# A change to a kernel

A Trainium2 kernel in raw Bass. Each change is traced through the code before it is run; then its result is given, and at the end why.

## The inputs

From the reference program:

~~~python
D_MODEL = 1024
BATCH = 1
SEQ = 2048
DEPTH = 1
DEC_BATCH = 1
DEC_SEQ = 64
PAST_LEN = 1024
CHUNK = 64
A_HEADS = 6
A_HEAD_DIM = 64
A_WIDTH = A_HEADS * A_HEAD_DIM
A_PAST_CHUNKS = 8
A_PAST_ROWS = A_PAST_CHUNKS * CHUNK
A_BAND = A_PAST_ROWS + CHUNK
A_REL_MIN = -(CHUNK - 1)
A_REL_MAX = 128
A_REL_SIZE = A_REL_MAX - A_REL_MIN + 1
ATT_SCALE = A_HEAD_DIM ** -0.5
B_HEADS = 6
B_HEAD_DIM = 64
B_WIDTH = B_HEADS * B_HEAD_DIM
B_GROUPS = 2
B_HPG = B_HEADS // B_GROUPS
B_STATE = 128
B_CONV = 4
B_CONV_DIM = B_WIDTH + 2 * B_GROUPS * B_STATE
SSD_CHUNK = 128
C_GROUPS = 4
C_GROUP_DIM = 64
C_WIDTH = C_GROUPS * C_GROUP_DIM
C_CHUNK = 128
D_MIX = A_WIDTH + B_WIDTH + C_WIDTH
IN_SIZES = (A_WIDTH, A_WIDTH, A_WIDTH, B_WIDTH, B_CONV_DIM, B_HEADS, C_WIDTH, C_WIDTH)
N_IN = 3 * A_WIDTH + B_WIDTH + B_CONV_DIM + B_HEADS + 2 * C_WIDTH
D_FF = 2816
FFN_CONV = 3
DN_ALPHA = (2 * DEPTH) ** 0.25
DN_BETA = (8 * DEPTH) ** -0.25
LN_EPS = 1e-5
RMS_EPS = 1e-5
~~~

The reference program's inputs, by name, type and shape:

~~~text
x_prompt: float32 [1, 2048, 1024]
x_sample: float32 [1, 64, 1024]
cache_attn_k: float32 [1, 1, 512, 6, 64]
cache_attn_v: float32 [1, 1, 512, 6, 64]
state_ssm: float32 [1, 1, 6, 64, 128]
state_ssm_conv: float32 [1, 1, 3, 896]
state_ffn_conv: float32 [1, 1, 2, 5632]
ln_in_g: float32 [1024]
ln_in_b: float32 [1024]
w_in: float32 [1, 1024, 2950]
attn_rel_bias: float32 [1, 6, 192]
ssm_conv_w: float32 [1, 4, 896]
ssm_conv_b: float32 [1, 896]
ssm_dt_bias: float32 [1, 6]
ssm_a_log: float32 [1, 6]
ssm_d: float32 [1, 6]
gmlp_w: float32 [1, 4, 128, 128]
gmlp_b: float32 [1, 4, 128]
mix_norm_g: float32 [1, 1024]
w_out: float32 [1, 1024, 1024]
ln1_g: float32 [1, 1024]
ln1_b: float32 [1, 1024]
ffn_w_in: float32 [1, 1024, 5632]
ffn_conv_w: float32 [1, 3, 5632]
ffn_conv_b: float32 [1, 5632]
ffn_w_out: float32 [1, 2816, 1024]
ln2_g: float32 [1, 1024]
ln2_b: float32 [1, 1024]
~~~

## The kernel

This version passes the check below. Parts that the changes do not touch are left out, as marked.

~~~python
from contextlib import ExitStack
import concourse.bass as bass
from concourse import mybir
F32 = mybir.dt.float32
F32R = mybir.dt.float32r
ALU = mybir.AluOpType
ACT = mybir.ActivationFunctionType
AX_X = mybir.AxisListType.X
P = 128
D = 1024
KD = D // P
SEQ = 2048
NSMP = 64
ROWS = SEQ + NSMP
NT = SEQ // P
CACHE = 512
HEADS = 6
HD = 64
AW = HEADS * HD
STATE = 128
XBC = AW + 4 * STATE
NXBC = XBC // P
CW = 256
# ... lines 24 to 34 left out
def wait_if(eng, sem, value):
    if not isinstance(value, int) or value > 0:
        eng.wait_ge(sem, value)
def alone(eng):
    eng.nop(nofuse=True)
def tile_rows(t):
    if isinstance(t, int):
        return slice(t * P, t * P + (NSMP if t == NT else P))
    return bass.ds(t * P, P)
def n_rows(t):
    return NSMP if isinstance(t, int) and t == NT else P
# ... lines 46 to 48 left out
    def sb(self, name, shape, dt=F32):
        return self.ctx.enter_context(self.nc.sbuf_tensor(f"{self.stage}_{name}", shape, dt))
    def ps(self, name, shape):
        return self.ctx.enter_context(self.nc.psum_tensor(f"{self.stage}_{name}", shape, F32))
    def sem(self, name):
        return self.nc.alloc_semaphore(f"{self.stage}_{name}")
# ... lines 55 to 65 left out
def project_rows(nc, d):
    with nc.cleanup_on_exit(), ExitStack() as ctx:
        m = Place(nc, ctx, "pr")
        cols = [(V0, 512), (V0 + 512, 256), (G0, CW), (DT0, HEADS + CW)]
# ... lines 70 to 72 left out
        w_hi, w_lo = m.sb("w_hi", [P, KD, NW], F32R), m.sb("w_lo", [P, KD, NW], F32R)
# ... lines 74 to 79 stand in the diff
        v_out, z_out = m.sb("v_out", [P, 2, AW]), m.sb("z_out", [P, 2, AW])
        uv_out, dt_out = m.sb("uv_out", [P, 2, 2 * CW]), m.sb("dt_out", [P, 2, 8])
        ps_y, ps_t = m.ps("ps_y", [P, 2, 3, 512]), m.ps("ps_t", [P, KD, P])
# ... lines 83 to 86 left out
        x_loaded = [m.sem("x_loaded0"), m.sem("x_loaded1")]
# ... lines 88 to 94 stand in the diff
        y_stored = [m.sem("y_stored0"), m.sem("y_stored1")]
        def half(t):
# ... lines 97 to 105 left out
        with nc.Block() as block:
            @block.sync
            def _(sp):
                sp.dma_start(x[:, 0, :], d["x_prompt"][0:P, :]).then_inc(first_x_loaded, 16)
                for k in range(KD):
                    if k == 1:
                        sp.dma_start(g_bc[:], bc_row(d["ln_in_g"], D)).then_inc(gb_loaded, 16)
                        sp.dma_start(b_bc[:], bc_row(d["ln_in_b"], D)).then_inc(gb_loaded, 16)
                    for (c, n), a in zip(cols, at):
                        sp.dma_start(w_raw[:, k, a:a + n], d["w_in"][k * P:(k + 1) * P, c:c + n]).then_inc(w_loaded[k], 16)
                def step(t, p, i):
                    n = n_rows(t)
# ... lines 118 to 129 stand in the diff
                    sp.dma_start(d["dt_rows"][tile_rows(t), :], dt_out[:n, p, :HEADS]).then_inc(y_stored[p], 16)
                    sp.wait_ge(act_out_done, t + 1)
                    alone(sp)
                    sp.dma_start(d["z_rows"][tile_rows(t), :], z_out[:n, p, :]).then_inc(y_stored[p], 16)
                    sp.dma_start(d["uv_rows"][tile_rows(t), :], uv_out[:n, p, :]).then_inc(y_stored[p], 16)
# ... lines 135 to 141 stand in the diff
                make_identity(pool, ident, zero_done, ident_done)
                def load_x(t, p):
                    if isinstance(t, int) and t == NT:
                        pool.dma_start(x[:NSMP, p, :], d["x_sample"]).then_inc(x_loaded[p], 16)
                    else:
                        pool.dma_start(x[:, p, :], d["x_prompt"][tile_rows(t), :]).then_inc(x_loaded[p], 16)
# ... lines 148 to 156 left out
            def _(act):
                def weights_hi(ks):
                    for k in ks:
                        act.wait_ge(w_loaded[k], 64)
                        act.copy(w_hi[:, k, :], w_raw[:, k, :]).then_inc(w_hi_done, 1)
# ... lines 162 to 165 left out
                def hi(t, p, i):
# ... lines 167 to 175 stand in the diff
                weights_hi(range(3, 5))
                root(1)
                weights_hi(range(5, KD))
                def step(t, p, i):
# ... lines 180 to 184 left out
                    act.wait_ge(y_done, t + 1)
# ... lines 186 to 195 left out
            def _(dve):
# ... lines 197 to 201 left out
                def norm(t, p, i):
# ... lines 203 to 220 left out
                    if not (isinstance(t, int) and t < 2):
                        dve.wait_ge(xr_stored[p], 16 * i)
                        dve.wait_ge(t_done, t - 1)
                    dve.scalar_tensor_tensor(out=xr[:n, p, :], in0=x[:n, p, :], scalar=mv[:n, 0:1], in1=g_bc[:n, :],
                                             op0=ALU.subtract, op1=ALU.mult).then_inc(xg_done, 1)
                    dve.wait_ge(xg_done, t + 1)
                    dve.scalar_tensor_tensor(out=xr[:n, p, :], in0=xr[:n, p, :], scalar=rs[:n, :], in1=b_bc[:n, :],
                                             op0=ALU.mult, op1=ALU.add).then_inc(xr_done, 1)
                def lo(t, p):
                    n = n_rows(t)
                    dve.wait_ge(hi_done, t + 1)
                    dve.tensor_tensor(xt_lo[:, p, :, :n], ps_t[:, :, :n], xt_hi[:, p, :, :n].bitcast(F32),
                                      ALU.subtract).then_inc(lo_done, 1)
                norm(0, 0, 0)
                weights_lo(range(0, 3))
                lo(0, 0)
# ... lines 237 to 239 left out
                def step(t, p, i):
# ... lines 241 to 245 left out
                    dve.wait_ge(y_done, t + 1)
# ... lines 247 to 253 left out
            def _(pe):
                pe.wait_ge(ident_done, 1)
                def turn(t, p):
# ... lines 257 to 262 stand in the diff
                turn(0, 0)
                def step(t, p, i):
# ... lines 265 to 268 left out
                    pe.wait_ge(lo_done, t + 1)
# ... lines 270 to 287 left out
                    last.then_inc(y_done, 1)
                tiles(pe, step)
def project_features(nc, d):
    with nc.cleanup_on_exit(), ExitStack() as ctx:
        m = Place(nc, ctx, "pf")
        GN = 304
        NG = ROWS // GN
        TAIL = SEQ - NG * GN
        NM = (2 * AW + XBC) // P
        NQK = 2 * AW // P
# ... lines 298 to 303 stand in the diff
        conv, conv_out = m.sb("conv", [P, 2, GN]), m.sb("conv_out", [P, 2, GN])
# ... lines 305 to 309 left out
        w_hi_done, w_lo_done = m.sem("w_hi_done"), m.sem("w_lo_done")
# ... lines 311 to 316 stand in the diff
        xbc_stored = [m.sem("xbc_stored0"), m.sem("xbc_stored1")]
        state_stored = m.sem("state_stored")
        table_loaded, ext_done, ext_stored = m.sem("table_loaded"), m.sem("ext_done"), m.sem("ext_stored")
        def width(g):
            return ROWS - NG * GN if isinstance(g, int) and g == NG else GN
        def gcols(g):
            if isinstance(g, int):
                return slice(g * GN, g * GN + width(g))
            return bass.ds(g * GN, GN)
        def groups(eng, step):
            step(0, 0, 0)
            step(1, 1, 0)
            with eng.Fori(1, NG // 2) as i:
# ... lines 330 to 335 stand in the diff
            return isinstance(g, int) and g == NG
        def xbc_count(g, j):
            return (NXBC + 1 - j % 2) // 2 * g + j // 2
        with nc.Block() as block:
            @block.sync
# ... lines 341 to 349 stand in the diff
                    rows = slice(k * P, (k + 1) * P)
                    sp.dma_start(w_raw[:, k % 4, 0:2 * AW], d["w_in"][rows, 0:2 * AW]).then_inc(w_loaded[k % 4], 16)
                    sp.dma_start(w_raw[:, k % 4, 2 * AW:], d["w_in"][rows, X0:X0 + XBC]).then_inc(w_loaded[k % 4], 16)
                def step(g, p, i):
                    n = width(g)
                    for j in range(NQK):
                        sp.wait_ge(qk_lo_done, NQK * g + j + 1)
                        alone(sp)
                        rows = slice(j * P, (j + 1) * P)
                        sp.dma_start(d["qk_hi"][rows, gcols(g)], qk_hi[:, j % 2, :n].bitcast(F32)).then_inc(qk_stored[j % 2], 16)
                        sp.dma_start(d["qk_lo"][rows, gcols(g)], qk_lo[:, j % 2, :n].bitcast(F32)).then_inc(qk_stored[j % 2], 16)
                    for j in range(NXBC):
                        sp.wait_ge(silu_done, NXBC * g + j + 1)
                        alone(sp)
                        sp.dma_start(d["xbc_t"][:, j, gcols(g)], conv_out[:, j % 2, :n]).then_inc(xbc_stored[j % 2], 16)
                groups(sp, step)
                sp.wait_ge(conv_done, NXBC * (NG + 1))
# ... lines 367 to 371 left out
                for p in range(2):
                    sp.wait_ge(qk_stored[p], 32 * (NQK // 2) * (NG + 1))
                    sp.wait_ge(xbc_stored[p], 16 * xbc_count(NG + 1, p))
            @block.gpsimd
# ... lines 376 to 383 stand in the diff
                pool.dma_start(shift[:], d["ssm_conv_b"].rearrange("(m p) -> p m", p=P), allow_slow_non_contiguous=True).then_inc(small_loaded, 16)
# ... lines 385 to 398 left out
# ... lines 399 to 405 stand in the diff
                with pool.Fori(1, NG // 2 - 1) as i:
                    step(2 * i, 0, i)
                    step(2 * i + 1, 1, i)
                step(NG - 2, 0, NG // 2 - 1)
            @block.scalar
            def _(act):
# ... lines 412 to 419 stand in the diff
                        act.wait_ge(y_done, NM * g + j + 1)
                        act.mul(qk_hi[:, j % 2, :n], ps_y[:, j, :n], scale(j)).then_inc(evac_done, 1)
                    def silu(j):
                        if not (isinstance(g, int) and g == 0 and j < 2):
                            act.wait_ge(xbc_stored[j % 2], 16 * xbc_count(g, j))
                        act.wait_ge(conv_done, NXBC * g + j + 1)
                        if tail(g):
# ... lines 427 to 430 left out
                    for j in range(NXBC):
                        wait_if(act, conv_done, NXBC * g + j - (1 if j != 0 else 0) if j != 1 else NXBC * g)
                        act.wait_ge(y_done, NM * g + NQK + j + 1)
                        y = ps_y[:, (NQK + j) % 8, :n]
                        if tail(g):
                            act.copy(cin[:, j % 2, 3:3 + TAIL], y[:, :TAIL])
                            act.copy(cin[:, j % 2, TAIL + 6:n + 6], y[:, TAIL:]).then_inc(evac_done, 1)
                        else:
                            act.copy(cin[:, j % 2, 3:3 + n], y).then_inc(evac_done, 1)
# ... lines 440 to 444 left out
            def _(dve):
                for k in range(KD):
# ... lines 447 to 456 stand in the diff
                        dve.wait_ge(evac_done, NM * g + j + 1)
                        alone(dve)
                        dve.scalar_tensor_tensor(out=qk_lo[:, j % 2, :n], in0=ps_y[:, j, :n], scalar=scale(j),
                                                 in1=qk_hi[:, j % 2, :n].bitcast(F32), op0=ALU.mult,
                                                 op1=ALU.subtract).then_inc(qk_lo_done, 1)
                    for j in range(NXBC):
                        u, b = NXBC * g + j, j % 2
                        c = cin[:, b]
                        nc_ = n + 3 if tail(g) else n
                        y = conv[:, b, :nc_]
                        dve.wait_ge(evac_done, NM * g + NQK + j + 1)
                        if tail(g):
# ... lines 469 to 489 left out
            def _(pe):
# ... lines 491 to 497 stand in the diff
                                        xt_hi[:, p, k, :n], xt_lo[:, p, k, :n], k == 0, k == KD - 1)
                        if k == KD - 1:
                            last.then_inc(y_done, 1)
                    first = isinstance(g, int) and g == 0
# ... lines 502 to 508 stand in the diff
                    for j in range(8 if first else 0, NM):
                        wait_if(pe, evac_done, NM * g + j - 4)
# ... lines 511 to 523 left out
        self.width = CACHE + NSMP if self.smp else self.nb * P
# ... lines 525 to 536 left out
def attention(nc, d):
    with nc.cleanup_on_exit(), ExitStack() as ctx:
# ... lines 539 to 549 left out
        ps_s, ps_t, ps_o = m.ps("ps_s", [P, 2, 1024]), m.ps("ps_t", [P, 1024]), m.ps("ps_o", [P, 2, 512])
# ... lines 551 to 590 left out
        with nc.Block() as block:
            @block.sync
            def _(sp):
# ... lines 594 to 596 left out
                def load(b, p):
                    done = smp_loaded if b.smp else loaded[p]
                    n = b.nq
                    cols = tile_rows(b.t)
# ... lines 601 to 642 left out
                    pool.dma_start(d["mixed"][tile_rows(b.t), 0:AW], o[:b.nq, p, :]).then_inc(o_stored[p], 16)
# ... lines 644 to 747 left out
            def _(pe):
# ... lines 749 to 825 left out
                for b in range(5):
                    n = P if b < 4 else NSMP
                    dst = ps_s[:n, b // 2, (b % 2) * 512:(b % 2) * 512 + AW] if b < 4 else ps_t[:n, 0:AW]
                    cols = slice(SEQ - CACHE + b * P, SEQ - CACHE + b * P + n)
# ... lines 830 to 834 left out
def ssd_and_gmlp(nc, d):
    with nc.cleanup_on_exit(), ExitStack() as ctx:
# ... lines 837 to 851 left out
        rows = m.sb("rows", [P, 2, AW + 2 * STATE])
# ... lines 853 to 885 left out
        with nc.Block() as block:
# ... lines 887 to 907 left out
                    sp.dma_start(d["mixed"][tile_rows(t), 2 * AW:], oc[:n, p, :]).then_inc(o_stored[p], 16)
                    sp.wait_ge(ob_done, t + 1)
                    alone(sp)
                    sp.dma_start(d["mixed"][tile_rows(t), AW:2 * AW], ob[:n, p, :]).then_inc(o_stored[p], 16)
# ... lines 912 to 987 left out
            def _(dve):
                count = [0]
# ... lines 990 to 1162 left out
def mix_out(nc, d):
    with nc.cleanup_on_exit(), ExitStack() as ctx:
        m = Place(nc, ctx, "mo")
        segs = [(0, AW), (AW, AW), (2 * AW, CW)]
        w_raw = m.sb("w_raw", [P, KD, D])
        w_hi, w_lo = m.sb("w_hi", [P, KD, D], F32R), m.sb("w_lo", [P, KD, D], F32R)
        g_mix, g_ln, b_ln = m.sb("g_mix", [P, D]), m.sb("g_ln", [P, D]), m.sb("b_ln", [P, D])
# ... lines 1170 to 1176 stand in the diff
        zero_done, ident_done = m.sem("zero_done"), m.sem("ident_done")
# ... lines 1178 to 1182 left out
        m_turned, m_hi_done, m_lo_done, mm_done = m.sem("m_turned"), m.sem("m_hi_done"), m.sem("m_lo_done"), m.sem("mm_done")
# ... lines 1184 to 1190 stand in the diff
            step(0, 0, 0)
# ... lines 1192 to 1201 left out
        with nc.Block() as block:
            @block.sync
            def _(sp):
# ... lines 1205 to 1209 left out
                    sp.dma_start(mx[:n, p, :], d["mixed"][tile_rows(t), :]).then_inc(mx_loaded[p], 16)
# ... lines 1211 to 1215 left out
                    sp.dma_start(x[:n, p, :], d["x_rows"][tile_rows(t), :]).then_inc(x_loaded[p], 16)
# ... lines 1217 to 1227 left out
                tiles(sp, step)
# ... lines 1229 to 1239 stand in the diff
                pool.dma_start(g_mix[:], bc_row(d["mix_norm_g"], D)).then_inc(g_mix_loaded, 16)
                pool.dma_start(g_ln[:], bc_row(d["ln1_g"], D)).then_inc(vec_loaded, 16)
# ... lines 1242 to 1253 stand in the diff
                        pool.wait_ge(y_done, t + 1)
                        alone(pool)
                        pool.dma_start(d["x1_rows"][tile_rows(t), :], y[:n, p, :]).then_inc(y_stored[p], 16)
                    if not (isinstance(t, int) and t == 0):
                        store_yt(t - 1, 1 - p)
# ... lines 1259 to 1265 stand in the diff
                    n = n_rows(t)
# ... lines 1267 to 1272 left out
                def hi_m(t, p):
                    n = n_rows(t)
                    act.wait_ge(m_turned, t + 1)
# ... lines 1276 to 1287 stand in the diff
                        act.copy(w_hi[:, k, :], w_raw[:, k, :]).then_inc(w_hi_done, 1)
# ... lines 1289 to 1294 left out
                def step(t, p, i):
# ... lines 1296 to 1299 left out
                        squares(t + 2, p, i + 1)
# ... lines 1301 to 1309 stand in the diff
                    n = n_rows(t)
# ... lines 1311 to 1322 left out
                def lo_m(t, p):
                    n = n_rows(t)
# ... lines 1325 to 1335 stand in the diff
                        dve.tensor_tensor(w_lo[:, k, :], w_raw[:, k, :], w_hi[:, k, :].bitcast(F32),
                                          ALU.subtract).then_inc(w_lo_done, 1)
# ... lines 1338 to 1343 left out
                def step(t, p, i):
# ... lines 1345 to 1370 left out
                    dve.scalar_tensor_tensor(out=y[:n, p, :], in0=y[:n, p, :], scalar=mv[:n, 0:1], in1=g_ln[:n, :],
                                             op0=ALU.subtract, op1=ALU.mult).then_inc(gain_done, 1)
# ... lines 1373 to 1382 stand in the diff
                def turn_m(t, p):
# ... lines 1384 to 1388 left out
                    last.then_inc(m_turned, 1)
# ... lines 1390 to 1396 stand in the diff
                turn_m(0, 0)
# ... lines 1398 to 1424 left out
def ffn_up(nc, d):
    with nc.cleanup_on_exit(), ExitStack() as ctx:
        m = Place(nc, ctx, "fu")
        H = 2
        GW = 424
        NG = -(-ROWS // GW)
        REST = SEQ - (NG - 1) * GW
        LASTW = REST + NSMP
# ... lines 1433 to 1438 stand in the diff
        smp = m.sb("smp", [P, 2, H + NSMP])
        conv = m.sb("conv", [P, 2, GW])
        gate, h = m.sb("gate", [P, NG, GW]), m.sb("h", [P, 2, GW])
# ... lines 1442 to 1445 left out
# ... lines 1446 to 1451 stand in the diff
# ... lines 1452 to 1455 left out
        def pairs(eng, step):
            step(0, True)
# ... lines 1458 to 1463 stand in the diff
            return 2 * g + half if isinstance(j, int) and j == 0 else NG * half + g
        def split_next(j, v):
            if isinstance(j, int) and j == 0:
                return {U - 2: 0, U - 1: 1}.get(v)
            return {NG: 0, U - 1: 1}.get(v)
        def one(a, m_):
            return a[:, m_:m_ + 1] if isinstance(m_, int) else a[:, bass.ds(m_, 1)]
        def gwidth(g):
            return LASTW if g == NG - 1 else GW
        def stored_before(j, g):
            return ((NG + 1) // 2 if g % 2 == 0 else NG // 2) * j + g // 2
        with nc.Block() as block:
            @block.sync
            def _(sp):
                def load_w(j, half):
# ... lines 1479 to 1500 stand in the diff
                def step(j, more):
                    for half in range(2 if more else 0):
                        sp.wait_ge(w_hi_done, 2 * j + half + 1)
                        sp.wait_ge(w_lo_done, 2 * j + half + 1)
                        alone(sp)
                        load_w(j + 1, half)
                    for g in range(NG):
                        sp.wait_ge(h_done, NG * j + g + 1)
                        alone(sp)
                        k = slice(j, j + 1) if isinstance(j, int) else bass.ds(j, 1)
                        sp.dma_start(d["h_t"][:, k, g * GW:g * GW + gwidth(g)].rearrange("p a c -> p (a c)"),
                                     h[:, g % 2, :gwidth(g)]).then_inc(h_stored[g % 2], 16)
# ... lines 1513 to 1520 left out
            def _(pool):
# ... lines 1522 to 1524 left out
                def step(j, more):
                    for g in range(NG):
# ... lines 1527 to 1529 left out
                        pool.wait_ge(gate_done, NG * j + g + 1)
# ... lines 1531 to 1535 left out
            def _(act):
                def split_hi(j, half):
                    act.wait_ge(w_loaded[half], 16 * (j + 1))
                    if isinstance(j, int) and j == 1:
                        act.wait_ge(mm_done, place(0, half, NG - 1) + 1)
# ... lines 1541 to 1550 stand in the diff
                        half, g = group(j, v)
# ... lines 1552 to 1557 stand in the diff
                        else:
                            if v < 2:
                                act.wait_ge(h_done, NG * j)
                            if v >= NG + 2:
                                act.wait_ge(h_done, NG * j + v - NG - 1)
                            if 2 <= v < NG + 2:
                                act.wait_ge(gate_done, NG * j + v - 1)
                        if g == NG - 1:
                            act.copy(smp[:, half, H:], ps_y[:, v % 8, H + REST:H + LASTW])
                            last2 = ps_y[:, v % 8, REST:REST + 2 * NSMP].rearrange("p (a b) -> p a b", b=NSMP)[:, :, 0:2]
                            act.copy(one_state(mt), last2).then_inc(smp_done, 1)
# ... lines 1569 to 1582 left out
                act.copy(states_t[:, 0, :], ps_y[0:2 * MT, 0, 0:P]).then_inc(states_done, 1)
                act.copy(states_t[:, 1, :], ps_y[0:2 * MT, 0, P:2 * P]).then_inc(states_done, 1)
            @block.vector
            def _(dve):
# ... lines 1587 to 1593 stand in the diff
                    for v in range(U):
                        half, g = group(j, v)
                        u = U * j + v
# ... lines 1597 to 1602 stand in the diff
                            dve.wait_ge(smp_done, 2 * j + half + 1)
                            s = smp[:, half]
                            m_ = slice(mt, mt + 1) if isinstance(mt, int) else bass.ds(mt, 1)
                            dve.tensor_copy(s[:, 0:H], vecs[:, 4:6, m_].rearrange("p a b -> p (a b)")).then_inc(smp_in_done, 1)
                            dve.wait_ge(smp_in_done, 4 * (2 * j + half) + 1)
                            cs = c[:, REST:LASTW]
                            dve.tensor_scalar(cs, s[:, 0:NSMP], w0, b, ALU.mult, ALU.add).then_inc(smp_in_done, 1)
                            dve.wait_ge(smp_in_done, 4 * (2 * j + half) + 2)
                            dve.scalar_tensor_tensor(out=cs, in0=s[:, 1:1 + NSMP], scalar=w1, in1=cs, op0=ALU.mult,
                                                     op1=ALU.add).then_inc(smp_in_done, 1)
                            dve.wait_ge(smp_in_done, 4 * (2 * j + half) + 3)
# ... lines 1614 to 1624 left out
            def _(pe):
# ... lines 1626 to 1632 left out
                def step(j, more):
# ... lines 1634 to 1647 stand in the diff
# ... lines 1648 to 1654 left out
def ffn_down(nc, d):
    with nc.cleanup_on_exit(), ExitStack() as ctx:
# ... lines 1657 to 1675 left out
        rs_done, gain_done, y_done = m.sem("rs_done"), m.sem("gain_done"), m.sem("y_done")
# ... lines 1677 to 1716 left out
                    sp.dma_start(y[:n_rows(t), p, :], d["x1_rows"][tile_rows(t), :]).then_inc(x_loaded[p], 16)
# ... lines 1718 to 1863 left out
OUTPUTS = [
    ("y_prompt", (SEQ, D), (1, SEQ, D)), ("y_sample", (NSMP, D), (1, NSMP, D)),
# ... lines 1866 to 1868 left out
    ("sample_k", (NSMP, AW), (1, 1, NSMP, HEADS, HD)), ("sample_v", (NSMP, AW), (1, 1, NSMP, HEADS, HD)),
    ("sample_ssm", (AW, STATE), (1, 1, HEADS, HD, STATE)), ("sample_ssm_conv", (3, XBC), (1, 1, 3, XBC)),
# ... lines 1871 to 1880 stand in the diff
# ... lines 1881 to 1895 left out
~~~

## The check

Each version is built for the chip and then run in the instruction-level simulator with its race detector on. The run must end, and the outputs must be finite and agree with the reference within bounds. A version can fail by a data race, a semaphore race, a deadlock, NaN or inf, wrong values, a read of memory that it has not written, or a refusal by the build. The simulator fills memory that was never written with NaN and refuses most reads of bytes that still belong to an earlier tile.

## Change 1, to the kernel above

~~~diff
--- before.py
+++ after.py
@@ -74,6 +74,7 @@
         x = m.sb("x", [P, 2, D])
         xr = m.sb("xr", [P, 2, D])
         xt_hi, xt_lo = m.sb("xt_hi", [P, 2, KD, P], F32R), m.sb("xt_lo", [P, 2, KD, P], F32R)
+        xt = m.sb("xt", [P, 2, KD, P])
         g_bc, b_bc = m.sb("g_bc", [P, D]), m.sb("b_bc", [P, D])
         stats, mv, sd, rs = m.sb("stats", [P, 2, 6]), m.sb("mv", [P, 2]), m.sb("sd", [P, 2]), m.sb("rs", [P, 1])
         ident = m.sb("ident", [P, P])
@@ -88,7 +89,7 @@
         first_x_loaded = m.sem("first_x_loaded")
         bn_done, aggr_done, var_done, sd_done = m.sem("bn_done"), m.sem("aggr_done"), m.sem("var_done"), m.sem("sd_done")
         rs_done, xg_done, xr_done = m.sem("rs_done"), m.sem("xg_done"), m.sem("xr_done")
-        t_done, hi_done, lo_done, y_done = m.sem("t_done"), m.sem("hi_done"), m.sem("lo_done"), m.sem("y_done")
+        t_done, xt_done, hi_done, lo_done, y_done = m.sem("t_done"), m.sem("xt_done"), m.sem("hi_done"), m.sem("lo_done"), m.sem("y_done")
         vdt_done, act_out_done = m.sem("vdt_done"), m.sem("act_out_done")
         xr_stored = [m.sem("xr_stored0"), m.sem("xr_stored1")]
         xt_stored = [m.sem("xt_stored0"), m.sem("xt_stored1")]
@@ -118,12 +119,9 @@
                     sp.wait_ge(xr_done, t + 1)
                     alone(sp)
                     sp.dma_start(d["x_rows"][tile_rows(t), :], xr[:n, p, :]).then_inc(xr_stored[p], 16)
-                    sp.wait_ge(hi_done, t + 1)
+                    sp.wait_ge(xt_done, t + 1)
                     alone(sp)
-                    sp.dma_start(d["xt_hi"][:, :, tile_rows(t)], xt_hi[:, p, :, :n].bitcast(F32)).then_inc(xt_stored[p], 16)
-                    sp.wait_ge(lo_done, t + 1)
-                    alone(sp)
-                    sp.dma_start(d["xt_lo"][:, :, tile_rows(t)], xt_lo[:, p, :, :n].bitcast(F32)).then_inc(xt_stored[p], 16)
+                    sp.dma_start(d["xt"][:, :, tile_rows(t)], xt[:, p, :, :n]).then_inc(xt_stored[p], 16)
                     sp.wait_ge(vdt_done, t + 1)
                     alone(sp)
                     sp.dma_start(d["v_rows"][tile_rows(t), :], v_out[:n, p, :]).then_inc(y_stored[p], 16)
@@ -135,7 +133,7 @@
                 tiles(sp, step)
                 for p, count in ((0, 9), (1, 8)):
                     sp.wait_ge(xr_stored[p], 16 * count)
-                    sp.wait_ge(xt_stored[p], 32 * count)
+                    sp.wait_ge(xt_stored[p], 16 * count)
                     sp.wait_ge(y_stored[p], 64 * count)
             @block.gpsimd
             def _(pool):
@@ -167,9 +165,11 @@
                     n = n_rows(t)
                     act.wait_ge(t_done, t + 1)
                     if not (isinstance(t, int) and t < 2):
-                        act.wait_ge(xt_stored[p], 32 * i)
                         act.wait_ge(y_done, t - 1)
                     act.copy(xt_hi[:, p, :, :n], ps_t[:, :, :n]).then_inc(hi_done, 1)
+                    if not (isinstance(t, int) and t < 2):
+                        act.wait_ge(xt_stored[p], 16 * i)
+                    act.copy(xt[:, p, :, :n], ps_t[:, :, :n]).then_inc(xt_done, 1)
                 root(0)
                 weights_hi(range(0, 3))
                 hi(0, 0, 0)
@@ -257,6 +257,7 @@
                     n = n_rows(t)
                     pe.wait_ge(xr_done, t + 1)
                     wait_if(pe, lo_done, t)
+                    wait_if(pe, xt_done, t)
                     for k in range(KD):
                         last = pe.transpose(ps_t[:, k, :n], xr[:n, p, k * P:(k + 1) * P], ident[:n, :n])
                     last.then_inc(t_done, 1)
@@ -298,6 +299,7 @@
         W = 2 * AW + XBC
         w_raw = m.sb("w_raw", [P, 4, W])
         w_hi, w_lo = m.sb("w_hi", [P, KD, W], F32R), m.sb("w_lo", [P, KD, W], F32R)
+        xt = m.sb("xt", [P, 2, KD, GN])
         xt_hi, xt_lo = m.sb("xt_hi", [P, 2, KD, GN], F32R), m.sb("xt_lo", [P, 2, KD, GN], F32R)
         qk_hi, qk_lo = m.sb("qk_hi", [P, 2, GN], F32R), m.sb("qk_lo", [P, 2, GN], F32R)
         cin = m.sb("cin", [P, 2, 3 + GN])
@@ -311,6 +313,7 @@
         small_loaded, halo_zeroed = m.sem("small_loaded"), m.sem("halo_zeroed")
         xt_loaded = [m.sem("xt_loaded0"), m.sem("xt_loaded1")]
         first_xt_loaded = [m.sem("first_xt_loaded0"), m.sem("first_xt_loaded1")]
+        xt_hi_done, xt_lo_done = m.sem("xt_hi_done"), m.sem("xt_lo_done")
         y_done, evac_done, qk_lo_done = m.sem("y_done"), m.sem("evac_done"), m.sem("qk_lo_done")
         halo_in_done, conv_done, tap_done, silu_done = m.sem("halo_in_done"), m.sem("conv_done"), m.sem("tap_done"), m.sem("silu_done")
         qk_stored = [m.sem("qk_stored0"), m.sem("qk_stored1")]
@@ -330,6 +333,8 @@
                 step(2 * i, 0, i)
                 step(2 * i + 1, 1, i)
             step(NG, 0, NG // 2)
+        def half_features(e):
+            return slice(e * KD // 2, (e + 1) * KD // 2)
         def scale(j):
             return HD ** -0.5 if j < NQK // 2 else 1.0
         def tail(g):
@@ -341,9 +346,8 @@
             def _(sp):
                 for k in range(KD):
                     if k in (1, 3):
-                        ks = slice(0, KD // 2) if k == 1 else slice(KD // 2, KD)
-                        for part, to in (("xt_hi", xt_hi), ("xt_lo", xt_lo)):
-                            sp.dma_start(to[:, 0, ks, :].bitcast(F32), d[part][:, ks, 0:GN]).then_inc(first_xt_loaded[k // 2], 16)
+                        ks = half_features(k // 2)
+                        sp.dma_start(xt[:, 0, ks, :], d["xt"][:, ks, 0:GN]).then_inc(first_xt_loaded[k // 2], 16)
                     if k >= 4:
                         sp.wait_ge(w_hi_done, k - 3)
                         sp.wait_ge(w_lo_done, k - 3)
@@ -376,8 +380,7 @@
             def _(pool):
                 def load_xt(g, p):
                     n = width(g)
-                    pool.dma_start(xt_hi[:, p, :, :n].bitcast(F32), d["xt_hi"][:, :, gcols(g)]).then_inc(xt_loaded[p], 16)
-                    pool.dma_start(xt_lo[:, p, :, :n].bitcast(F32), d["xt_lo"][:, :, gcols(g)]).then_inc(xt_loaded[p], 16)
+                    pool.dma_start(xt[:, p, :, :n], d["xt"][:, :, gcols(g)]).then_inc(xt_loaded[p], 16)
                 for c in range(4):
                     pool.dma_start(taps[:, :, c], d["ssm_conv_w"][c].rearrange("(m p) -> p m", p=P),
                                    allow_slow_non_contiguous=True).then_inc(small_loaded, 16)
@@ -399,7 +402,8 @@
                 pool.wait_ge(ext_stored, 16)
                 def step(g, p, i):
                     if not isinstance(g, int) or g + 2 <= NG:
-                        pool.wait_ge(y_done, NM * (g + 1))
+                        pool.wait_ge(xt_lo_done, g + 2)
+                        alone(pool)
                         load_xt(g + 2, p)
                 step(0, 0, 0)
                 step(1, 1, 0)
@@ -412,8 +416,19 @@
                 for k in range(KD):
                     act.wait_ge(w_loaded[k % 4], 32 * (k // 4 + 1))
                     act.copy(w_hi[:, k, :], w_raw[:, k % 4, :]).then_inc(w_hi_done, 1)
+                    if k in (0, 3):
+                        ks = half_features(k // 3)
+                        act.wait_ge(first_xt_loaded[k // 3], 16)
+                        act.copy(xt_hi[:, 0, ks, :], xt[:, 0, ks, :]).then_inc(xt_hi_done, 1)
+                def split_hi(g, p, i):
+                    n = width(g)
+                    act.wait_ge(xt_loaded[p], 16 * (i + p))
+                    wait_if(act, y_done, NM * (g - 1))
+                    act.copy(xt_hi[:, p, :, :n], xt[:, p, :, :n]).then_inc(xt_hi_done, 1)
                 def step(g, p, i):
                     n = width(g)
+                    if not tail(g):
+                        split_hi(g + 1, 1 - p, i + p)
                     for j in range(NQK):
                         if not (isinstance(g, int) and g == 0 and j < 2):
                             act.wait_ge(qk_stored[j % 2], 32 * (NQK // 2 * g + j // 2))
@@ -447,10 +462,22 @@
                     dve.wait_ge(w_hi_done, k + 1)
                     dve.tensor_tensor(w_lo[:, k, :], w_raw[:, k % 4, :], w_hi[:, k, :].bitcast(F32),
                                       ALU.subtract).then_inc(w_lo_done, 1)
+                    if k in (0, 3):
+                        ks = half_features(k // 3)
+                        dve.wait_ge(xt_hi_done, k // 3 + 1)
+                        dve.tensor_tensor(xt_lo[:, 0, ks, :], xt[:, 0, ks, :], xt_hi[:, 0, ks, :].bitcast(F32),
+                                          ALU.subtract).then_inc(xt_lo_done, 1)
+                def split_lo(g, p):
+                    n = width(g)
+                    dve.wait_ge(xt_hi_done, g + 2)
+                    dve.tensor_tensor(xt_lo[:, p, :, :n], xt[:, p, :, :n], xt_hi[:, p, :, :n].bitcast(F32),
+                                      ALU.subtract).then_inc(xt_lo_done, 1)
                 dve.wait_ge(small_loaded, 128)
                 dve.wait_ge(halo_zeroed, 1)
                 def step(g, p, i):
                     n = width(g)
+                    if not tail(g):
+                        split_lo(g + 1, 1 - p)
                     for j in range(NQK):
                         if not (isinstance(g, int) and g == 0 and j < 2):
                             dve.wait_ge(qk_stored[j % 2], 32 * (NQK // 2 * g + j // 2))
@@ -491,7 +518,7 @@
                 def step(g, p, i):
                     n = width(g)
                     if not (isinstance(g, int) and g == 0):
-                        pe.wait_ge(xt_loaded[p], 32 * (i + p))
+                        pe.wait_ge(xt_lo_done, g + 2)
                     def product(j, k):
                         c = slice(j * P, (j + 1) * P)
                         last = products(pe, ps_y[:, j % 8, :n], w_hi[:, k, c], w_lo[:, k, c],
@@ -502,7 +529,7 @@
                     if first:
                         for k in range(KD):
                             if k % (KD // 2) == 0:
-                                pe.wait_ge(first_xt_loaded[k // (KD // 2)], 32)
+                                pe.wait_ge(xt_lo_done, k // (KD // 2) + 1)
                             pe.wait_ge(w_lo_done, k + 1)
                             for j in range(8):
                                 product(j, k)
@@ -1170,7 +1197,7 @@
         mx, x, y = m.sb("mx", [P, 2, D]), m.sb("x", [P, 2, D]), m.sb("y", [P, 2, D])
         sq, ss, rms, inv = m.sb("sq", [P, D]), m.sb("ss", [P, 3]), m.sb("rms", [P, 3]), m.sb("inv", [P, 3])
         mt_hi, mt_lo = m.sb("mt_hi", [P, 2, KD, P], F32R), m.sb("mt_lo", [P, 2, KD, P], F32R)
-        yt_hi, yt_lo = m.sb("yt_hi", [P, 2, KD, P], F32R), m.sb("yt_lo", [P, 2, KD, P], F32R)
+        yt = m.sb("yt", [P, 2, KD, P])
         stats, mv, sd, rs = m.sb("stats", [P, 2, 6]), m.sb("mv", [P, 2]), m.sb("sd", [P, 2]), m.sb("rs", [P, 1])
         ident = m.sb("ident", [P, P])
         ps_m, ps_y, ps_t = m.ps("ps_m", [P, KD, P]), m.ps("ps_y", [P, 2, D]), m.ps("ps_t", [P, KD, P])
@@ -1184,7 +1211,7 @@
         sum_done, bn_done, aggr_done, var_done, sd_done = (m.sem("sum_done"), m.sem("bn_done"), m.sem("aggr_done"), m.sem("var_done"),
                                                            m.sem("sd_done"))
         rs_done, gain_done, y_done = m.sem("rs_done"), m.sem("gain_done"), m.sem("y_done")
-        y_turned, y_hi_done, y_lo_done = m.sem("y_turned"), m.sem("y_hi_done"), m.sem("y_lo_done")
+        y_turned, yt_done = m.sem("y_turned"), m.sem("yt_done")
         smp_stored = m.sem("smp_stored")
         y_stored, yt_stored = [m.sem("y_stored0"), m.sem("y_stored1")], [m.sem("yt_stored0"), m.sem("yt_stored1")]
         def tiles(eng, step):
@@ -1229,11 +1256,9 @@
                 rows = slice(SEQ, ROWS)
                 sp.wait_ge(y_done, NT + 1)
                 sp.dma_start(d["x1_rows"][rows, :], y[:NSMP, 0, :]).then_inc(smp_stored, 16)
-                sp.wait_ge(y_hi_done, NT + 1)
-                sp.dma_start(d["x1t_hi"][:, :, rows], yt_hi[:, 0, :, :NSMP].bitcast(F32)).then_inc(smp_stored, 16)
-                sp.wait_ge(y_lo_done, NT + 1)
-                sp.dma_start(d["x1t_lo"][:, :, rows], yt_lo[:, 0, :, :NSMP].bitcast(F32)).then_inc(smp_stored, 16)
-                sp.wait_ge(smp_stored, 48)
+                sp.wait_ge(yt_done, NT + 1)
+                sp.dma_start(d["x1t"][:, :, rows], yt[:, 0, :, :NSMP]).then_inc(smp_stored, 16)
+                sp.wait_ge(smp_stored, 32)
             @block.gpsimd
             def _(pool):
                 make_identity(pool, ident, zero_done, ident_done)
@@ -1242,12 +1267,9 @@
                 pool.dma_start(b_ln[:], bc_row(d["ln1_b"], D)).then_inc(vec_loaded, 16)
                 def store_yt(t, p):
                     n = n_rows(t)
-                    pool.wait_ge(y_hi_done, t + 1)
+                    pool.wait_ge(yt_done, t + 1)
                     alone(pool)
-                    pool.dma_start(d["x1t_hi"][:, :, tile_rows(t)], yt_hi[:, p, :, :n].bitcast(F32)).then_inc(yt_stored[p], 16)
-                    pool.wait_ge(y_lo_done, t + 1)
-                    alone(pool)
-                    pool.dma_start(d["x1t_lo"][:, :, tile_rows(t)], yt_lo[:, p, :, :n].bitcast(F32)).then_inc(yt_stored[p], 16)
+                    pool.dma_start(d["x1t"][:, :, tile_rows(t)], yt[:, p, :, :n]).then_inc(yt_stored[p], 16)
                 def step(t, p, i):
                     n = n_rows(t)
                     if not (isinstance(t, int) and t == NT):
@@ -1259,7 +1281,7 @@
                 tiles(pool, step)
                 for p in range(2):
                     pool.wait_ge(y_stored[p], 16 * 8)
-                    pool.wait_ge(yt_stored[p], 32 * 8)
+                    pool.wait_ge(yt_stored[p], 16 * 8)
             @block.scalar
             def _(act):
                 def squares(t, p, i):
@@ -1276,12 +1298,12 @@
                     if not early(t):
                         act.wait_ge(mm_done, t - 1)
                     act.copy(mt_hi[:, p, :, :n], ps_m[:, :, :n]).then_inc(m_hi_done, 1)
-                def hi_y(t, p, i):
+                def take_yt(t, p, i):
                     n = n_rows(t)
                     act.wait_ge(y_turned, t + 1)
                     if not early(t):
-                        act.wait_ge(yt_stored[p], 32 * i)
-                    act.copy(yt_hi[:, p, :, :n], ps_t[:, :, :n]).then_inc(y_hi_done, 1)
+                        act.wait_ge(yt_stored[p], 16 * i)
+                    act.copy(yt[:, p, :, :n], ps_t[:, :, :n]).then_inc(yt_done, 1)
                 def weights_hi(ks):
                     for k in ks:
                         act.wait_ge(w_loaded[k], 16)
@@ -1301,9 +1323,9 @@
                     act.wait_ge(var_done, t + 1)
                     act.activation(sd[:n, 1:2], sd[:n, 0:1], ACT.Sqrt).then_inc(sd_done, 1)
                     if not (isinstance(t, int) and t == 0):
-                        hi_y(t - 1, 1 - p, i - 1 + p)
+                        take_yt(t - 1, 1 - p, i - 1 + p)
                 tiles(act, step)
-                hi_y(NT, 0, NT // 2)
+                take_yt(NT, 0, NT // 2)
             @block.vector
             def _(dve):
                 def scale(t, p):
@@ -1325,11 +1347,6 @@
                     dve.wait_ge(m_hi_done, t + 1)
                     dve.tensor_tensor(mt_lo[:, p, :, :n], ps_m[:, :, :n], mt_hi[:, p, :, :n].bitcast(F32),
                                       ALU.subtract).then_inc(m_lo_done, 1)
-                def lo_y(t, p):
-                    n = n_rows(t)
-                    dve.wait_ge(y_hi_done, t + 1)
-                    dve.tensor_tensor(yt_lo[:, p, :, :n], ps_t[:, :, :n], yt_hi[:, p, :, :n].bitcast(F32),
-                                      ALU.subtract).then_inc(y_lo_done, 1)
                 def weights_lo(ks):
                     for k in ks:
                         dve.wait_ge(w_hi_done, k + 1)
@@ -1373,10 +1390,7 @@
                     dve.wait_ge(gain_done, t + 1)
                     dve.scalar_tensor_tensor(out=y[:n, p, :], in0=y[:n, p, :], scalar=rs[:n, :], in1=b_ln[:n, :],
                                              op0=ALU.mult, op1=ALU.add).then_inc(y_done, 1)
-                    if not (isinstance(t, int) and t == 0):
-                        lo_y(t - 1, 1 - p)
                 tiles(dve, step)
-                lo_y(NT, 0)
             @block.tensor
             def _(pe):
                 pe.wait_ge(ident_done, 1)
@@ -1390,7 +1404,7 @@
                 def turn_y(t, p):
                     n = n_rows(t)
                     pe.wait_ge(y_done, t + 1)
-                    wait_if(pe, y_lo_done, t)
+                    wait_if(pe, yt_done, t)
                     for k in range(KD):
                         last = pe.transpose(ps_t[:, k, :n], y[:n, p, k * P:(k + 1) * P], ident[:n, :n])
                     last.then_inc(y_turned, 1)
@@ -1433,6 +1447,7 @@
         U = 2 * NG
         MT = 2 * KF
         xt_hi, xt_lo = m.sb("xt_hi", [P, KD, H + ROWS], F32R), m.sb("xt_lo", [P, KD, H + ROWS], F32R)
+        xt = m.sb("xt", [P, 2, KD, GW])
         w_raw = m.sb("w_raw", [P, 2, KD, P])
         w_hi, w_lo = m.sb("w_hi", [P, 2, KD, P], F32R), m.sb("w_lo", [P, 2, KD, P], F32R)
         vec_rows, vecs = m.sb("vec_rows", [2 * MT, 3, P]), m.sb("vecs", [P, 6, MT])
@@ -1446,6 +1461,7 @@
         vec_loaded, vec_turned, vec_done, edge_done = m.sem("vec_loaded"), m.sem("vec_turned"), m.sem("vec_done"), m.sem("edge_done")
         xt_loaded = [m.sem(f"xt_loaded{g}") for g in range(NG)]
         second_xt_loaded = m.sem("second_xt_loaded")
+        xt_hi_done, xt_lo_done = m.sem("xt_hi_done"), m.sem("xt_lo_done")
         w_loaded = [m.sem("w_loaded0"), m.sem("w_loaded1")]
         w_hi_done, w_lo_done = m.sem("w_hi_done"), m.sem("w_lo_done")
         mm_done, smp_done, tap0_done, smp_in_done, tap1_done, conv_done, gate_done, h_done = (
@@ -1458,6 +1474,12 @@
             with eng.Fori(1, KF - 1) as j:
                 step(j, True)
             step(KF - 1, False)
+        def half_features(e):
+            return slice(e * KD // 2, (e + 1) * KD // 2)
+        def split_parts(e):
+            g = max(e - 1, 0)
+            ks = half_features(e) if e < 2 else slice(0, KD)
+            return g, ks, slice(H + g * GW, H + g * GW + gwidth(g))
         def group(j, v):
             return (v % 2, v // 2) if isinstance(j, int) and j == 0 else (v // NG, v % NG)
         def place(j, half, g):
@@ -1479,22 +1501,19 @@
                     c = j * P + half * DFF
                     cols = slice(c, c + P) if isinstance(c, int) else bass.ds(c, P)
                     sp.dma_start(w_raw[:, half], d["ffn_w_in"][:, cols].rearrange("(k p) c -> p k c", p=P)).then_inc(w_loaded[half], 16)
-                def load_first_xt(ks, done):
-                    for part, to in (("x1t_hi", xt_hi), ("x1t_lo", xt_lo)):
-                        sp.dma_start(to[:, ks, H:H + GW].bitcast(F32), d[part][:, ks, 0:GW]).then_inc(done, 16)
                 def load_xt(g):
-                    c = slice(g * GW, g * GW + gwidth(g))
-                    to = slice(H + g * GW, H + g * GW + gwidth(g))
-                    sp.dma_start(xt_hi[:, :, to].bitcast(F32), d["x1t_hi"][:, :, c]).then_inc(xt_loaded[g], 16)
-                    sp.dma_start(xt_lo[:, :, to].bitcast(F32), d["x1t_lo"][:, :, c]).then_inc(xt_loaded[g], 16)
+                    if g >= 2:
+                        sp.wait_ge(xt_lo_done, g)
+                    n = gwidth(g)
+                    sp.dma_start(xt[:, g % 2, :, :n], d["x1t"][:, :, g * GW:g * GW + n]).then_inc(xt_loaded[g], 16)
                 taps = d["ffn_conv_w"].rearrange("c (m p) -> (c m) p", p=P)
                 sp.dma_start(vec_rows[:, 0, :], taps[0:2 * MT, :]).then_inc(vec_loaded, 16)
                 sp.dma_start(vec_rows[0:MT, 1, :], taps[2 * MT:3 * MT, :]).then_inc(vec_loaded, 16)
                 sp.dma_start(vec_rows[MT:2 * MT, 1, :], d["ffn_conv_b"].rearrange("(m p) -> m p", p=P)).then_inc(vec_loaded, 16)
                 sp.dma_start(vec_rows[:, 2, :], d["state_ffn_conv"].rearrange("c (m p) -> (c m) p", p=P)).then_inc(vec_loaded, 16)
                 load_w(0, 0)
-                load_first_xt(slice(0, KD // 2), xt_loaded[0])
-                load_first_xt(slice(KD // 2, KD), second_xt_loaded)
+                for ks, done in ((half_features(0), xt_loaded[0]), (half_features(1), second_xt_loaded)):
+                    sp.dma_start(xt[:, 0, ks, :], d["x1t"][:, ks, 0:GW]).then_inc(done, 16)
                 load_w(0, 1)
                 for g in range(1, NG):
                     load_xt(g)
@@ -1541,10 +1560,16 @@
                     else:
                         wait_if(act, mm_done, U * (j - 1) + NG * (half + 1))
                     act.copy(w_hi[:, half], w_raw[:, half]).then_inc(w_hi_done, 1)
-                split_hi(0, 0)
+                def split_xt_hi(e):
+                    g, ks, cols = split_parts(e)
+                    act.wait_ge(second_xt_loaded if e == 1 else xt_loaded[g], 16)
+                    act.copy(xt_hi[:, ks, cols], xt[:, g % 2, ks, :gwidth(g)]).then_inc(xt_hi_done, 1)
                 act.wait_ge(vec_turned, 1)
                 act.copy(vecs[:].rearrange("p a b -> p (a b)"), ps_y[:, 0, 0:6 * MT]).then_inc(vec_done, 1)
                 act.wait_ge(vec_done, 1)
+                split_hi(0, 0)
+                split_xt_hi(0)
+                split_xt_hi(1)
                 split_hi(0, 1)
                 def step(j, more):
                     for v in range(U):
@@ -1552,6 +1577,8 @@
                         u = U * j + v
                         mt = j + half * KF
                         n = REST if g == NG - 1 else GW
+                        if isinstance(j, int) and j == 0 and half == 0 and g + 1 < NG:
+                            split_xt_hi(g + 2)
                         act.wait_ge(mm_done, u + 1)
                         if isinstance(j, int) and j == 0:
                             wait_if(act, (gate_done, h_done)[half], g)
@@ -1587,7 +1614,14 @@
                 def split_lo(j, half):
                     dve.wait_ge(w_hi_done, 2 * j + half + 1)
                     dve.tensor_tensor(w_lo[:, half], w_raw[:, half], w_hi[:, half].bitcast(F32), ALU.subtract).then_inc(w_lo_done, 1)
+                def split_xt_lo(e):
+                    g, ks, cols = split_parts(e)
+                    dve.wait_ge(xt_hi_done, e + 1)
+                    dve.tensor_tensor(xt_lo[:, ks, cols], xt[:, g % 2, ks, :gwidth(g)], xt_hi[:, ks, cols].bitcast(F32),
+                                      ALU.subtract).then_inc(xt_lo_done, 1)
                 split_lo(0, 0)
+                split_xt_lo(0)
+                split_xt_lo(1)
                 split_lo(0, 1)
                 dve.wait_ge(vec_done, 1)
                 def step(j, more):
@@ -1597,6 +1631,8 @@
                         mt = j + half * KF
                         n = REST if g == NG - 1 else GW
                         c, y = conv[:, v % 2], ps_y[:, v % 8]
+                        if isinstance(j, int) and j == 0 and half == 0 and g + 1 < NG:
+                            split_xt_lo(g + 2)
                         w0, w1, w2, b = (one(vecs[:, e, :], mt) for e in (0, 1, 2, 3))
                         dve.wait_ge(tap0_done, u + 1)
                         if g == NG - 1:
@@ -1634,14 +1670,14 @@
                     for v in range(U):
                         half, g = group(j, v)
                         if isinstance(j, int) and j == 0 and half == 0:
-                            pe.wait_ge(xt_loaded[g], 32)
+                            pe.wait_ge(xt_lo_done, g + 2 if g else 1)
                         if g == 0:
                             pe.wait_ge(w_lo_done, 2 * j + half + 1)
                         wait_if(pe, conv_done, U * j + v - 1)
                         n = H + gwidth(g)
                         for k in range(KD):
                             if isinstance(j, int) and j == 0 and v == 0 and k == KD // 2:
-                                pe.wait_ge(second_xt_loaded, 32)
+                                pe.wait_ge(xt_lo_done, 2)
                             last = products(pe, ps_y[:, v % 8, :n], w_hi[:, half, k, :], w_lo[:, half, k, :],
                                             xt_hi[:, k, g * GW:g * GW + n], xt_lo[:, k, g * GW:g * GW + n],
                                             k == 0, k == KD - 1)
@@ -1871,10 +1907,10 @@
     ("sample_gmlp_v", (NSMP, CW), (1, 1, NSMP, CW)), ("sample_ffn_conv", (2, 2 * DFF), (1, 1, 2, 2 * DFF)),
 ]
 SCRATCH = [
-    ("x_rows", (ROWS, D), F32), ("xt_hi", (P, KD, ROWS), F32), ("xt_lo", (P, KD, ROWS), F32),
+    ("x_rows", (ROWS, D), F32), ("xt", (P, KD, ROWS), F32),
     ("v_rows", (ROWS, AW), F32), ("z_rows", (ROWS, AW), F32), ("dt_rows", (ROWS, HEADS), F32), ("uv_rows", (ROWS, 2 * CW), F32),
     ("qk_hi", (2 * AW, ROWS), F32), ("qk_lo", (2 * AW, ROWS), F32), ("xbc_t", (P, NXBC, ROWS), F32), ("rel_ext", (HEADS, WIN + P), F32),
-    ("mixed", (ROWS, D), F32), ("x1_rows", (ROWS, D), F32), ("x1t_hi", (P, KD, ROWS), F32), ("x1t_lo", (P, KD, ROWS), F32),
+    ("mixed", (ROWS, D), F32), ("x1_rows", (ROWS, D), F32), ("x1t", (P, KD, ROWS), F32),
     ("h_t", (P, KF, ROWS), F32),
 ]
 def build(nc):
~~~

### Trace

1. The hunks in order.
 - project_rows: `xt` [P,2,KD,P] fp32 SBUF and `xt_done` are added. SP stores `xt` once (16 per tile) instead of hi and lo (32). ACT copies `ps_t` twice. PE `turn` also waits `xt_done`.
 - project_features: `xt` [P,2,KD,GN], `xt_hi_done`, `xt_lo_done` and `half_features` are added. SP and Pool load `xt`; ACT and DVE split it on chip; PE waits `xt_lo_done`.
 - mix_out: `yt` replaces `yt_hi`/`yt_lo`, `yt_done` replaces two semaphores, and `lo_y` is removed from DVE.
 - ffn_up: `xt` [P,2,KD,GW] staging is added, split by ACT and DVE in six pieces. SP loads wait on `xt_lo_done`. ACT's `vecs` copy moves ahead of its splits.
 - SCRATCH: `xt` and `x1t` replace the four hi/lo tensors.

2. Space, project_features. W = 768+896 = 1664. Bytes per partition: w_raw 26,624; w_hi and w_lo 106,496; xt_hi and xt_lo 38,912; xt 19,456; qk pair 4,864; cin 2,456; conv pair 4,864. The printed sum is 203,672. The Trainium skill gives about 208 KiB usable, so about 9,100 bytes remain for lines 305 to 309, where `taps`, `shift` and the table buffers may sit. Taps and shift take 140 bytes; the rest is unseen.

3. Space, ffn_up. GW=424, NG=5, KF=22, MT=44. xt_hi and xt_lo 8·2114·4·2 = 135,296; xt 27,136; w_raw 8,192; w pair 16,384; vec_rows 1,536; vecs 1,056; smp 528; conv 3,392; gate 8,480; h 3,392. The printed sum is 205,392. An identity (512), states (704) and `states_t` (1,024) would give 207,632, leaving about 5,200 bytes. Lines 1442 to 1445 are left out; nothing printed exceeds the limit. In mix_out the space shrinks by 8 KiB.

4. project_rows, slot reuse. `xt_hi` is no longer stored, so only PE and DVE read it. `act.wait_ge(y_done, t - 1)` proves PE finished tile t-2, and PE had waited `lo_done, t + 1` for that tile, so DVE's read is also finished. DVE's write of `xt_lo` follows `hi_done`, hence the same `y_done`. For `xt`, tile t=2i+p has i earlier stores in its slot: t=2 waits 16, t=16 waits 128. That store value is exact, because the next store waits for `xt_done, t + 1`. The final waits 16·9 and 16·8 match 9 even and 8 odd tiles.

5. project_rows, `ps_t`. After `hi_done`, DVE runs `dve.tensor_tensor(xt_lo[...], ps_t[...]...)` while ACT runs `act.copy(xt[:, p, :, :n], ps_t[:, :, :n])`. Is this a conflict? Neither writes `ps_t`, so no value can change and there is no read/write pair. PE's next transpose waits `wait_if(pe, lo_done, t)` and `wait_if(pe, xt_done, t)`, so both reads precede the overwrite. The Trainium skill's PSUM page, however, says that two engines touching one bank and quadrant together collide on the chip, two reads included. On silicon this is a real hazard. In the simulator it matters only if the detector counts pairs of reads. `ps_y` bears on that: columns of 512, 256, 256 and 262 fill three banks; v and part of z share bank 0, and dt and part of uv share bank 2. ACT and DVE each start from `y_done, t + 1`. Whether they are kept apart afterwards lies in omitted lines. This stays an open risk.

6. project_features, prologue. SP loads half 0 at k=1 and half 1 at k=3, before its first slot wait at k=4. ACT after k=0 waits `first_xt_loaded[0]` 16, and after k=3 `first_xt_loaded[1]` 16; `half_features(k // 3)` gives 0:4 and 4:8. DVE waits `xt_hi_done` 1 and 2, leaving `xt_lo_done`=2. PE waits 1 at k=0 and 2 at k=4. SP at k=4 needs only k=0's weight splits; k=0's input split needs the SP load already issued. No cycle.

7. project_features, main loop, NG=6, NM=13. ACT step 0 calls `split_hi(1, 1, 0)`: `xt_loaded[1]` 16, the first slot-1 load. Step 1 calls (2,0,1): `xt_loaded[0]` 16, correct since group 0 uses its own semaphores. Step 2 calls (3,1,1): 32. Step 5 calls (6,0,3): 48. The wait `NM * (g - 1)` for group 6 is 65, groups 0 to 4 complete, which frees slot 0. ACT had already met those products in step 4. DVE's `xt_hi_done, g + 2` is 3 for group 1 and 8 for group 6; PE's `xt_lo_done, g + 2` matches. Pool loading g+2 waits `xt_lo_done, g + 2`, so group g has been split by both engines: 2 for group 2, 6 for group 6.

8. Width at the last loop trip. In the loop g=2i+1 is a register, so group 6 is split with width 304, though Pool loads 288 through the integer `step(NG - 2, 0, ...)`. Are columns 288 to 303 unwritten? Slot 0 held full group 4 beforehand, so they are old finite bytes, written in order. PE reads `:n`=288 for the integer tail. Harmless. The load of group 1 is in Pool's omitted lines; ACT now depends on it at step 0, and no printed line makes Pool wait on ACT steps before it.

9. mix_out. `take_yt(t)` waits `yt_stored[p]` 16·i and `turn_y` waits `yt_done, t`, so `ps_t` is not overwritten while ACT reads it. Sixteen prompt tiles give 8 stores per slot (128); the sample adds two stores, 32 on `smp_stored`. Removing `lo_y` also removes DVE's indirect wait for the transpose that reads `y`. Does a later `y` write overrun PE? The write lines 1345 to 1370 and PE's step are left out. ACT takes t-1 within step t, which fits a PE order of `turn_y(t-1)` before the next tile's matmuls; DVE's dependence on `mm_done` would then order it, since matmuls finish in program order. The omitted lines must confirm that.

10. ffn_up. `split_parts`: e=0,1 are halves of group 0, and e=2..5 are groups 1..4. ACT and DVE call e=2 at v=0, e=3 at v=2, e=4 at v=4 and e=5 at v=6. SP's load 2 needs `xt_lo_done` 2, load 3 needs 3 (v=0), load 4 needs 4 (v=2). Thus SP leaves this loop without any `h` store being required: the first `h` slot reuse is at v=5. PE waits 1 then 2 for group 0, then 3,4,5,6. Its two halo columns belong to the preceding group or the edge. The last width is 352+64=416.

11. ffn_up's reordered prologue: SP loads `vec_rows` first, so ACT's `vec_turned` wait does not depend on its later splits. DVE needs w hi, then both xt halves, then the second w hi, the order ACT produces. Operands are SBUF fp32 sources and fp32r outputs, the form already used for weights. DMA sides agree in shape; the new DRAM names are declared and written by the preceding stage.

12. No printed count, slot reuse or dependency fails, and the arithmetic is the same split made later. The riskiest new access is ACT's second `ps_t` read beside DVE's read: its overwrite is closed by `wait_if(pe, xt_done, t)`, while its bank overlap remains the chief doubt. Next are the lost transitive wait on `y` and unseen space. Since both `ps_t` accesses are reads, a pass is the better forecast.

Verdict before the run: it passes the check (chance of passing: 66 in 100).

### Result

The version failed with a data race.

~~~text
PsumBankConflict: PSUM bank conflict (core 0): DVE READ(pr_ps_t) and the earlier Activation READ(pr_ps_t) both use PSUM bank 6, partitions 0-31, and nothing orders them: the earlier instruction is Activation instruction #6 and engine DVE is only synchronized with Activation instructions through #5.
Prior Instruction I-307 : ACT TensorCopy out=[dt.float32@pr_xt_set:[[2048, 128], [1, 1024]]] in=[dt.float32@pr_ps_t_set:[[1024, 128], [1, 1024]]]  update:S[pr_xt_done]++1
Current Instruction I-447 : DVE TensorTensor wait:S[pr_hi_done]>=1 out=[dt.float32r@pr_xt_lo_set:[[2048, 128], [1, 1024]]] in=[dt.float32@pr_ps_t_set:[[1024, 128], [1, 1024]], dt.float32@pr_xt_hi_set:[[2048, 128], [1, 1024]]] op=AluOpType.subtract  update:S[pr_lo_done]++1
~~~

## Trying a fix

Step 5 found this overlap. In `pr`, the message's Activation instruction #6 (I-307) is the new copy into `xt`; `hi_done` takes DVE's I-447 only through #5. Since `ps_y` fills six banks, bank 6 starts `ps_t`. DVE's subtraction must also wait for `xt_done`, keeping both copies.

~~~diff
--- before.py
+++ after.py
@@ -230,4 +230,5 @@
                     n = n_rows(t)
                     dve.wait_ge(hi_done, t + 1)
+                    dve.wait_ge(xt_done, t + 1)
                     dve.tensor_tensor(xt_lo[:, p, :, :n], ps_t[:, :, :n], xt_hi[:, p, :, :n].bitcast(F32),
                                       ALU.subtract).then_inc(lo_done, 1)
~~~

`xt_done` reaches t + 1 only after ACT's second `ps_t` read, so DVE's read follows it for every tile. DVE now also depends on `xt_stored` of tile t-2, whose SP step needs only earlier outputs; a cycle is unlikely, though some step lines are left out. No space or count changes. The main remaining risk is a fault hidden until now, such as the removed wait behind `y` in `mix_out`. Chance of passing: 80 in 100.

The patched version passed the check.

The run confirms that the wait cures the fault, at least under the check; the patched version was not run on a chip. Both of ACT's copies and the single stored `xt` stay. Given up is the overlap of DVE's subtraction with ACT's second copy. PE's `wait_if(pe, xt_done, t)` is now implied by its wait for `lo_done`. The removed wait behind `y` in `mix_out` brought no failure.

## Why change 1 failed

The rule that decides the case is in the Trainium skill's PSUM page and in the message: accesses of two engines to one bank and quadrant must be ordered, reads included. Before the change ACT read `ps_t` once, and `hi_done`, on which DVE waits, came from that read.

A chip would be harmed if the reads overlapped: the skill measures a ScalarE read with a VectorE read raising `PSUM_COLLISION`, with mostly wrong data.

The trace in hindsight. Step 5 found the exact pair and cited the right rule, then let it go with "In the simulator it matters only if the detector counts pairs of reads". Step 12 turned that into a pass: "Since both `ps_t` accesses are reads, a pass is the better forecast." Step 5's "Neither writes `ps_t`, so no value can change" is false on the chip, where colliding reads can return wrong data. Step 12's "No printed count, slot reuse or dependency fails" is false: no printed wait ordered DVE's read against ACT's second copy. The check's list does not name PSUM bank conflicts, but the run counted this one as a data race. Step 5's appeal to `ps_y` settled nothing, since the waits after `y_done` are unprinted.

The doubts on `y` order and space were not borne out: the patched version alters neither place and passed.

To carry over. When a change adds a read or a write of a PSUM tile on one engine, check that a wait orders it, before or after, with every access another engine makes to that bank and quadrant; two reads conflict as well. A semaphore raised by an earlier instruction of the same engine does not cover the added one.
